# A change to a kernel

A Trainium2 kernel in Tile. Each change is traced through the code before it is run; then its result is given, and at the end why.

## The inputs

From the reference program:

~~~python
D_MODEL = 1024
BATCH = 1
SEQ = 512
DEPTH = 1
BRANCH_WIDTH = D_MODEL // 2
N_BRANCH = 3
HGRN_KEY = 128
HGRN_VAL = 128
HGRN_HEADS = BRANCH_WIDTH // HGRN_KEY
HGRN_CHUNK = 64
LB_FLOOR = 1e-30
CONV_K = 3
SG_CHUNK = 128
SG_GROUPS = 4
SG_GROUP_DIM = BRANCH_WIDTH // SG_GROUPS
D_FF = 4 * D_MODEL
NORM_EPS = 1e-6
LN_EPS = 1e-5
IN_COLS = 9 * BRANCH_WIDTH + N_BRANCH * D_MODEL
kernel_name = 'hybrid_hgrn2_shortconv_spatialgate_block'
_first_inputs = setup_inputs
_narrow_inputs = setup_inputs
_drawn_inputs = setup_inputs
def setup_inputs(seed: int = 0) -> dict:
    key = jax.random.key(seed)
    ks = jax.random.split(key, 17)
    W, D = BRANCH_WIDTH, D_MODEL
    nrm = jax.random.normal
    f32 = jnp.float32
    return {
        'x': nrm(ks[0], (BATCH, SEQ, D), f32),
        'w_in': nrm(ks[1], (DEPTH, D, IN_COLS), f32) * D ** -0.5,
        'g_mix': 1.0 + 0.01 * nrm(ks[2], (DEPTH, D), f32),
        'lower_bounds': 0.1 * nrm(ks[3], (DEPTH, W), f32),
        'g_hgrn_out': 1.0 + 0.01 * nrm(ks[4], (DEPTH, W), f32),
        'w_conv': nrm(ks[5], (DEPTH, CONV_K, W), f32) * CONV_K ** -0.5,
        'sg_ln_g': 1.0 + 0.01 * nrm(ks[6], (DEPTH, W), f32),
        'sg_ln_b': 0.01 * nrm(ks[7], (DEPTH, W), f32),
        'w_sg': nrm(ks[8], (DEPTH, SG_GROUPS, SG_CHUNK, SG_CHUNK), f32) * SG_CHUNK ** -0.5,
        'b_sg': 1.0 + 0.01 * nrm(ks[9], (DEPTH, SG_GROUPS, SG_CHUNK), f32),
        'w_branch': nrm(ks[10], (DEPTH, N_BRANCH, W, D), f32) * W ** -0.5,
        'w_o': nrm(ks[11], (DEPTH, D, D), f32) * D ** -0.5,
        'g_ffn': 1.0 + 0.01 * nrm(ks[12], (DEPTH, D), f32),
        'w_ff1': nrm(ks[13], (DEPTH, D, D_FF), f32) * D ** -0.5,
        'w_ff2': nrm(ks[14], (DEPTH, D_FF, D), f32) * D_FF ** -0.5,
        'g_final': 1.0 + 0.01 * nrm(ks[15], (D,), f32),
    }
def setup_inputs(seed=0):
    import zlib
    import numpy as np
    out = dict(_first_inputs(seed))
    spreads = {}
    factors = {'g_mix': 14.915,
     'g_hgrn_out': 64.0,
     'sg_ln_g': 64.0,
     'sg_ln_b': 64.0,
     'b_sg': 64.0,
     'g_ffn': 56.992,
     'g_final': 32.634}
    for name, (base, spread) in spreads.items():
        noise = np.random.default_rng([zlib.crc32(name.encode()), seed]).standard_normal(out[name].shape)
        drawn = base * np.exp(spread * noise) if base else spread * noise
        out[name] = __import__('jax').numpy.asarray(drawn.astype(out[name].dtype))
    for name, factor in factors.items():
        out[name] = (out[name] * factor).astype(out[name].dtype)
    return out
def setup_inputs(seed=0):
    out = dict(_narrow_inputs(seed))
    wider = {'g_hgrn_out': 12.0,
     'sg_ln_g': 12.0,
     'sg_ln_b': 12.0,
     'b_sg': 12.0,
     'g_ffn': 6.5,
     'g_final': 6.39}
    for name, times in wider.items():
        mean = out[name].mean()
        out[name] = (mean + times * (out[name] - mean)).astype(out[name].dtype)
    return out
def setup_inputs(seed=0):
    import zlib
    import numpy as np
    out = dict(_drawn_inputs(seed))
    spreads = {}
    factors = {'g_hgrn_out': 35.166, 'sg_ln_g': 2.914, 'sg_ln_b': 2.935}
    for name, (base, spread) in spreads.items():
        noise = np.random.default_rng([zlib.crc32(name.encode()), seed]).standard_normal(out[name].shape)
        drawn = base * np.exp(spread * noise) if base else spread * noise
        out[name] = __import__('jax').numpy.asarray(drawn.astype(out[name].dtype))
    for name, factor in factors.items():
        out[name] = (out[name] * factor).astype(out[name].dtype)
    return out
~~~

## The kernel

This version passes the check below. Lines that stand in the diff are not repeated here, as marked.

~~~python
from contextlib import ExitStack
import concourse.bass as bass
import concourse.tile as tile
from concourse import mybir
from concourse._compat import with_exitstack
F32 = mybir.dt.float32
F32R = mybir.dt.float32r
U8 = mybir.dt.uint8
AF = mybir.ActivationFunctionType
ALU = mybir.AluOpType
P = 128
S = 512
D = 1024
KD = D // P
BW = 512
NH = 4
DFF = 4096
NF = DFF // P
GF = 4
NG = NF // GF
EPS = 1e-6
# ... lines 22 to 27 stand in the diff
@with_exitstack
def trunk_kernel(ctx: ExitStack, tc, xT, w_f, w_t, w_bc, w_a, w_o, w_1, w_2, vecs, rows, w_sg, cst, lmask, out):
    nc = tc.nc
# ... lines 31 to 38 stand in the diff
        uid[0] += 1
        return f"{s}_{uid[0]}"
    def ct(shape, name, dt=F32):
        return cp.tile(shape, dt, name=name, tag=name)
    def xslot(i, dt):
        return rp.tile([P, S], dt, tag=f"x{i}", name=nm("x"))
    def zslot(i, dt):
        return rp.tile([P, S], dt, tag=f"z{i}", name=nm("z"))
    def hslot(i, dt):
# ... lines 48 to 55 stand in the diff
        return e.tensor_tensor(out=o, in0=a, in1=b, op=op)
    def raw():
        return wp.tile([P, 2 * S], F32, tag="raw", name=nm("raw"))
    def split(src, hi, lo):
        act.activation(hi, src, AF.Copy)
        tt(dve, lo, src, f(hi), ALU.subtract)
    def load_w(dram):
        r = raw()
        nc.sync.dma_start(r, dram)
        hi = wp.tile([P, 2 * S], F32R, tag="wh", name=nm("wh"))
        lo = wp.tile([P, 2 * S], F32R, tag="wl", name=nm("wl"))
        split(r, hi, lo)
        return hi, lo
    def mm3(o, lh, ll, rh, rl, start, stop):
        pe.matmul(o, lh, rh, start=start, stop=False)
        pe.matmul(o, lh, rl, start=False, stop=False)
        pe.matmul(o, ll, rh, start=False, stop=stop)
# ... lines 73 to 399 stand in the diff
        hi = xslot(2 * d2, F32R)
        lo = xslot(2 * d2 + 1, F32R)
        act.activation(hi, x2[d2], AF.Copy, scale=g)
        dve.scalar_tensor_tensor(out=lo, in0=x2[d2], scalar=g, in1=f(hi), op0=ALU.mult, op1=ALU.subtract)
        x2h.append(hi)
        x2l.append(lo)
# ... lines 406 to 412 stand in the diff
        ws = [load(i) for i in range(n)]
        accs = [acc() for _ in range(n)]
        for i in range(n):
            for k in range(KD - 1):
                mm3(accs[i], ws[i][0][:, cs(k)], ws[i][1][:, cs(k)], *rhs(k), k == 0, False)
        for i in range(n):
            k = KD - 1
            mm3(accs[i], ws[i][0][:, cs(k)], ws[i][1][:, cs(k)], *rhs(k), False, True)
            done(i, accs[i])
    def full(i, load, rhs, done):
        w = load(i)
        a = acc()
        for k in range(KD):
            mm3(a, w[0][:, cs(k)], w[1][:, cs(k)], *rhs(k), k == 0, k == KD - 1)
        done(i, a)
    ld_o = lambda i: load_w(w_o[i])
    staggered(2, ld_o, lambda k: mg[k], residual)
    for d2 in range(2, KD):
        full(d2, ld_o, lambda k: mg[k], residual)
    rstd2 = ct([P, 4], "rstd2")
    r2b = ct([P, S], "rb2")
# ... lines 434 to 446 stand in the diff
        hi, lo = zslot(s0, F32R), zslot(s0 + 1, F32R)
        split(t, hi, lo)
        hid[i] = (hi, lo)
    ld_1 = lambda i: load_w(w_1[i])
    def load_2(i):
        r = raw()
        nc.sync.dma_start(r, w_2[i])
        s0 = (i % 6) * 2
        hi, lo = hslot(s0, F32R), hslot(s0 + 1, F32R)
        split(r, hi, lo)
        return hi, lo
    def ff1(g):
        i0 = g * GF
        if g == 0:
            staggered(2, ld_1, lambda k: (x2h[k], x2l[k]), ff1_done)
            i0 += 2
        for i in range(i0, (g + 1) * GF):
            full(i, ld_1, lambda k: (x2h[k], x2l[k]), ff1_done)
    def ff2(g):
        w2 = [load_2(g * GF + i) for i in range(GF)]
        for d in range(KD):
            a = acc()
            for i in range(GF):
                hh, hl = hid[g * GF + i]
                mm3(a, w2[i][0][:, cs(d)], w2[i][1][:, cs(d)], hh, hl, i == 0, i == GF - 1)
            tt(dve, x2[d], x2[d], a, ALU.add)
    def ff2_last(g):
        w2 = [load_2(g * GF + i) for i in range(GF)]
# ... lines 475 to 481 stand in the diff
                    hh, hl = hid[g * GF + i]
                    mm3(a[:, :n2], w2[i][0][:, cs(d)], w2[i][1][:, cs(d)], hh[:, tk], hl[:, tk], i == 0, i == GF - 1)
                xv = x2[d][:, tk]
                tt(dve, xv, xv, a[:, :n2], ALU.add)
# ... lines 486 to 500 stand in the diff
                nc.sync.dma_start(out[d, :, tk], xv)
    for g in range(NG):
        ff1(g)
        if g >= 1:
            ff2(g - 1)
    ff2_last(NG - 1)
def _prepare(inp):
    import numpy as np
    a = {n: np.asarray(v) for n, v in inp.items()}
    w_in = a["w_in"][0]
    blk = w_in.reshape(KD, P, 60, P).transpose(2, 1, 0, 3).reshape(60, P, D)
    w_f = np.concatenate([blk[0:8], blk[12:16], blk[16:32], blk[36:]], axis=0)
    tok = w_in.reshape(4, 2, P, 15, BW).transpose(3, 0, 2, 1, 4).reshape(15, 4, P, 2 * BW)
# ... lines 514 to 520 stand in the diff
        return v.reshape(-1, P).T
    conv = a["w_conv"][0].reshape(3, 4, P).transpose(2, 1, 0).reshape(P, 12)
    vecs = np.concatenate([col(a["g_mix"][0]), col(a["lower_bounds"][0]), col(a["g_hgrn_out"][0]), conv,
                           col(a["g_ffn"][0]), col(a["g_final"]), col(a["sg_ln_g"][0]), col(a["sg_ln_b"][0])], axis=1)
    rows = a["b_sg"][0].reshape(1, -1)
    w_sg = a["w_sg"][0].transpose(2, 0, 1).reshape(P, 4 * P)
    i = np.arange(P)
    cst = np.concatenate([np.eye(P), i[:, None] <= i[None, :]], axis=1).astype(np.float32)
    s, t = i[:, None], i[None, :]
    ms = [(s <= t) & (s // 2 == t // 2)]
    for m in (2, 4, 8, 16, 32, 64):
        ms.append((s // (2 * m) == t // (2 * m)) & (s % (2 * m) < m) & (t % (2 * m) >= m))
    lmask = np.concatenate(ms, axis=1).astype(np.float32)
    return dict(xT=a["x"][0].T.reshape(KD, P, S), w_f=w_f, w_t=w_t, w_bc=w_bc, w_a=w_a, w_o=fm(a["w_o"][0], KD),
                w_1=fm(a["w_ff1"][0], NF), w_2=a["w_ff2"][0].reshape(NF, P, D), vecs=vecs, rows=rows, w_sg=w_sg,
                cst=cst, lmask=lmask)
def kernel(**inputs):
    import numpy as np
    import concourse.bacc as bacc
    from concourse.bass_utils import run_bass_kernel_spmd
    nc = bacc.Bacc("TRN2", target_bir_lowering=False, num_devices=1)
    arrays, args = {}, []
    for name, arr in _prepare(inputs).items():
        arr = np.ascontiguousarray(arr)
        arrays[name] = arr
        args.append(nc.dram_tensor(name, arr.shape, mybir.dt.from_np(arr.dtype), kind="ExternalInput").ap())
    args.append(nc.dram_tensor("out", (KD, P, S), F32, kind="ExternalOutput").ap())
    with tile.TileContext(nc) as tc:
        trunk_kernel(tc, *args)
    r = run_bass_kernel_spmd(nc, [arrays], core_ids=[0])
    o = np.asarray(r.results[0]["out"]).reshape(D, S)
    return np.ascontiguousarray(o.T).reshape(1, S, D)
~~~

## The check

Each version is built for the chip and then run in the instruction-level simulator with its race detector on. The run must end, and the outputs must be finite and agree with the reference within bounds. A version can fail by a data race, a semaphore race, a deadlock, NaN or inf, wrong values, a read of memory that it has not written, or a refusal by the build. The simulator fills memory that was never written with NaN and refuses most reads of bytes that still belong to an earlier tile. Tile gives a tile its slot at its first write; tiles of one tag take their slots in the order in which the code first writes them, while other ready work may be reordered; a deadlock over slots is found when the kernel is built.

## Change 1, to the kernel above

~~~diff
--- before.py
+++ after.py
@@ -22,6 +22,8 @@
 LN_EPS = 1e-5
 LB_FLOOR = 1e-30
 LOG_SHIFT = 50
+WARM = 9
+S0 = 9
 LN2 = 0.6931471805599453
 V_GMIX, V_LB, V_GH, V_CONV, V_GFFN, V_GFIN, V_LG, V_LB2, V_N = 0, 8, 12, 16, 28, 36, 44, 48, 52
 C_ID, C_TRI, C_N = 0, 128, 256
@@ -31,8 +33,7 @@
     cp = ctx.enter_context(tc.tile_pool(name="cp", bufs=1))
     wp = ctx.enter_context(tc.tile_pool(name="wp", bufs=3))
     rp = ctx.enter_context(tc.tile_pool(name="rp", bufs=1))
-    pa = ctx.enter_context(tc.tile_pool(name="pa", bufs=4, space=bass.MemoryType.PSUM))
-    px = ctx.enter_context(tc.tile_pool(name="px", bufs=4, space=bass.MemoryType.PSUM))
+    pa = ctx.enter_context(tc.tile_pool(name="pa", bufs=8, space=bass.MemoryType.PSUM))
     dve, act, pool, pe = nc.vector, nc.scalar, nc.gpsimd, nc.tensor
     uid = [0]
     def nm(s):
@@ -48,8 +49,6 @@
         return rp.tile([P, 2 * S], dt, tag=f"h{i}", name=nm("h"))
     def acc():
         return pa.tile([P, S], F32, tag="acc", name=nm("acc"))
-    def aux():
-        return px.tile([P, S], F32, tag="aux", name=nm("aux"))
     def f(ap):
         return ap.bitcast(F32)
     def tt(e, o, a, b, op):
@@ -73,327 +72,521 @@
     def cs(k, n=P):
         return slice(k * n, (k + 1) * n)
     vec = ct([P, V_N], "vec")
-    nc.gpsimd.dma_start(vec, vecs)
-    ones = ct([P, P], "ones")
-    pool.memset(ones, 1.0)
-    xh, xl = [], []
-    sq_tot = ct([P, S], "sq_tot")
-    wt0 = []
-    for k in range(KD):
-        r = raw()
-        xr, wr = r[:, :S], r[:, S:]
-        nc.sync.dma_start(xr, xT[k])
-        nc.sync.dma_start(wr, w_t[0, k // 2, :, cs(k % 2, S)])
-        hi = xslot(2 * k, F32R)
-        lo = xslot(2 * k + 1, F32R)
-        g = vec[:, V_GMIX + k:V_GMIX + k + 1]
-        act.activation(hi, xr, AF.Copy, scale=g)
-        dve.scalar_tensor_tensor(out=lo, in0=xr, scalar=g, in1=f(hi), op0=ALU.mult, op1=ALU.subtract)
-        wh = wp.tile([P, S], F32R, tag="wh", name=nm("wh"))
-        wl = wp.tile([P, S], F32R, tag="wl", name=nm("wl"))
-        split(wr, wh, wl)
-        wt0.append((wh, wl))
-        if k == 0:
-            act.activation(sq_tot, xr, AF.Square)
-        else:
-            sq = wp.tile([P, S], F32, tag="tmp", name=nm("sq"), bufs=6)
-            act.activation(sq, xr, AF.Square)
-            tt(pool, sq_tot, sq_tot, sq, ALU.add)
-        xh.append(hi)
-        xl.append(lo)
-        if k == 0:
-            a4 = [acc() for _ in range(4)]
-        for t in range(4):
-            mm3(a4[t], hi[:, cs(t)], lo[:, cs(t)], wh, wl, k == 0, k == KD - 1)
     cons = ct([P, C_N], "cons")
-    nc.gpsimd.dma_start(cons, cst)
     ident = cons[:, C_ID:C_ID + P]
     tri = cons[:, C_TRI:C_TRI + P]
     lm = ct([P, 7 * P], "lm", U8)
-    lf = raw()
-    nc.gpsimd.dma_start(lf[:, :7 * P], lmask)
-    dve.tensor_copy(lm, lf[:, :7 * P])
     sgb = ct([P, S], "sgb")
-    nc.gpsimd.dma_start(sgb, rows.to_broadcast([P, S]))
     wsm = ct([P, 4 * P], "wsm")
-    nc.gpsimd.dma_start(wsm, w_sg)
-    lb = vec[:, V_LB:V_LB + 4]
-    s4 = [ct([P, 4], f"s4_{i}") for i in range(6)]
-    tt(dve, s4[0], lb, lb, ALU.subtract)
-    act.activation(s4[0], s4[0], AF.Exp)
-    dve.reciprocal(s4[1], s4[0])
-    tt(dve, s4[0], s4[0], s4[1], ALU.mult)
-    tt(dve, s4[0], s4[0], s4[0], ALU.subtract)
-    lbs = s4[0]
-    cl = s4[1]
-    dve.tensor_scalar(out=cl, in0=lbs, scalar1=LB_FLOOR, scalar2=float(2.0 ** LOG_SHIFT), op0=ALU.max, op1=ALU.mult)
-    act.activation(cl, cl, AF.Ln)
-    dve.tensor_scalar(out=cl, in0=cl, scalar1=-LOG_SHIFT * LN2, scalar2=None, op0=ALU.add)
-    om = s4[2]
-    dve.tensor_scalar(out=om, in0=lbs, scalar1=-1.0, scalar2=1.0, op0=ALU.mult, op1=ALU.add)
-    al = s4[3]
-    act.activation(al, om, AF.Ln)
-    amc = s4[4]
-    tt(dve, amc, al, cl, ALU.subtract)
-    def rsqrt_cols(src_ps, n, inv, eps, name, dst=None):
-        a = wp.tile([P, 4], F32, tag="ra", name=nm("ra"))
-        s = wp.tile([P, 4], F32, tag="rs", name=nm("rs"))
-        r = dst if dst is not None else wp.tile([P, 4], F32, tag="rr", name=nm("rr"))
-        dve.tensor_scalar(out=a[:, :n], in0=src_ps, scalar1=inv, scalar2=eps, op0=ALU.mult, op1=ALU.add)
+    ones = ct([P, P], "ones")
+    one1 = ct([P, 1], "one1")
+    rstd = ct([P, 4], "rstd")
+    rb = ct([P, S], "rb")
+    rb2 = ct([P, S], "rb2")
+    def tmp(w=S):
+        return wp.tile([P, w], F32, tag="tmp", name=nm("tmp"), bufs=6)
+    def rsqrt_cols(src, n, inv, eps, dst):
+        a = wp.tile([P, 4], F32, tag="ra", name=nm("ra"), bufs=4)
+        s = wp.tile([P, 4], F32, tag="rs", name=nm("rs"), bufs=4)
+        r = dst
+        dve.tensor_scalar(out=a[:, :n], in0=src, scalar1=inv, scalar2=eps, op0=ALU.mult, op1=ALU.add)
         act.activation(s[:, :n], a[:, :n], AF.Sqrt)
         dve.reciprocal(r[:, :n], s[:, :n])
         tt(dve, s[:, :n], r[:, :n], r[:, :n], ALU.mult)
         tt(dve, s[:, :n], s[:, :n], a[:, :n], ALU.mult)
         dve.tensor_scalar(out=s[:, :n], in0=s[:, :n], scalar1=-0.5, scalar2=1.5, op0=ALU.mult, op1=ALU.add)
         tt(dve, r[:, :n], r[:, :n], s[:, :n], ALU.mult)
-        return r
+    def col4():
+        return wp.tile([P, 4], F32, tag="rr", name=nm("rr"), bufs=6)
     def col_sums(ps, src, n=4):
         for t in range(n):
             pe.matmul(ps[:, t:t + 1], src[:, cs(t)], ones[:, 0:1], start=True, stop=True)
-    def bcast(ps, cols, n=4):
-        dg = wp.tile([P, S], F32, tag="tmp", name=nm("dg"), bufs=6)
+    def diag(cols, n=4):
+        dg = tmp()
         for t in range(n):
             dve.tensor_scalar(out=dg[:, cs(t)], in0=ident, scalar1=cols[:, t:t + 1], scalar2=None, op0=ALU.mult)
+        return dg
+    def spread(ps, dg, n=4):
         for t in range(n):
             pe.matmul(ps[:, cs(t)], ones, dg[:, cs(t)], start=True, stop=True)
-    rstd = ct([P, 4], "rstd")
-    cps = aux()
-    col_sums(cps, sq_tot)
-    rsqrt_cols(cps[:, :4], 4, 1.0 / D, EPS, "r1", rstd)
-    rb = ct([P, S], "rb")
-    rb2 = ct([P, S], "rb2")
-    bps = aux()
-    bcast(bps, rstd)
-    act.activation(rb, bps, AF.Copy)
-    tt(pool, rb2, rb, rb, ALU.mult)
-    iv = ct([P, 4, BW], "iv")
-    for t in range(4):
-        act.activation(iv[:, t, :], a4[t], AF.Copy, scale=rstd[:, t:t + 1])
-    def proj(dram):
-        wh, wl = load_w(dram)
-        a = acc()
-        for k in range(KD):
-            mm3(a, wh[:, cs(k)], wl[:, cs(k)], xh[k], xl[k], k == 0, k == KD - 1)
-        return a
-    zt = [[(zslot((n * 4 + c) * 2, F32R), zslot((n * 4 + c) * 2 + 1, F32R)) for c in range(4)] for n in range(3)]
-    def lmk(i):
-        return lm[:, cs(i)].unsqueeze(1).to_broadcast([P, 4, P])
     def v4(ap):
         return ap.rearrange("p (b s) -> p b s", b=4)
-    def hgrn(h):
-        hs = [hslot((h % 2) * 6 + i, F32) for i in range(6)]
-        fp, t1, y, kk, qs, sg, A, go, QB, a256, a128, att = [hs[i // 2][:, cs(i % 2, S)] for i in range(12)]
-        a = proj(w_f[4 + h])
+    def vcol(i):
+        return vec[:, i:i + 1]
+    xh, xl = [], []
+    kk = [None] * NH
+    A = [None] * NH
+    iv = []
+    vln = []
+    heads = []
+    zt = [[None] * 4 for _ in range(3)]
+    part = {}
+    mg = []
+    s4 = [ct([P, 4], f"s4_{i}") for i in range(5)]
+    lbs, cl, om, al, amc = s4
+    units = []
+    pre, post = {}, {}
+    def at(table, slot, fn, *a):
+        table.setdefault(slot, []).append((fn, a))
+    def unit(src, mm, ev=None, n=2 * S):
+        units.append((src, n, mm, ev))
+        return len(units) - 1
+    def proj(j, ev):
+        def mm(w):
+            a = acc()
+            for k in range(KD):
+                mm3(a, w[0][:, cs(k)], w[1][:, cs(k)], xh[k], xl[k], k == 0, k == KD - 1)
+            return a
+        return unit(w_f[j], mm, ev)
+    def ev_f(h, a):
+        kk[h] = zslot(2 * h, F32)
+        A[h] = zslot(2 * h + 1, F32)
+        hs = [hslot(h * 4 + i, F32) for i in range(4)]
+        names = ("QA", "t1", "QB", "y", "q", "R", "go", "att")
+        d = {n: hs[i // 2][:, cs(i % 2, S)] for i, n in enumerate(names)}
+        heads.append(d)
+        fp = d["QA"]
         tt(dve, fp, a, rb, ALU.mult)
-        act.activation(t1, fp, AF.Abs)
-        act.activation(t1, t1, AF.Exp, scale=-1.0)
-        act.activation(t1, t1, AF.Ln, bias=1.0)
-        dve.scalar_tensor_tensor(out=y, in0=fp, scalar=0.0, in1=t1, op0=ALU.min, op1=ALU.subtract)
-        act.activation(kk, fp, AF.Sigmoid, scale=-1.0)
-        pool.tensor_scalar(out=kk, in0=kk, scalar1=om[:, h:h + 1], scalar2=0.0, op0=ALU.mult, op1=ALU.add)
-        act.activation(t1, y, AF.Abs, bias=amc[:, h:h + 1])
-        act.activation(t1, t1, AF.Exp, scale=-1.0)
-        act.activation(t1, t1, AF.Ln, bias=1.0)
-        dve.tensor_scalar(out=y, in0=y, scalar1=al[:, h:h + 1], scalar2=cl[:, h:h + 1], op0=ALU.add, op1=ALU.max)
-        tt(dve, A, y, t1, ALU.add)
-        a = proj(w_f[h])
-        tt(dve, qs, a, rb, ALU.mult)
-        act.activation(sg, qs, AF.Sigmoid)
-        tt(pool, qs, qs, sg, ALU.mult)
-        a = proj(w_f[8 + h])
-        tt(dve, go, a, rb, ALU.mult)
-        act.activation(go, go, AF.Sigmoid)
-        return dict(h=h, k=kk, q=qs, A=A, R=sg, go=go, QA=fp, QB=QB, a256=a256, a128=a128[:, :256], att=att, t1=t1, y=y)
-    def hgrn_mix(d):
-        h, kk, qs, A, R = d["h"], d["k"], d["q"], d["A"], d["R"]
-        att = d["att"]
-        pool.memset(att, 0.0)
-        def halves(ap, m):
-            v = ap.rearrange("p (b two m) -> p b two m", two=2, m=m)
-            return v[:, :, 0, :], v[:, :, 1, :]
-        def level_ps(lh, rh, mi):
-            ps = aux()
+        act.activation(kk[h], fp, AF.Sigmoid, scale=-1.0)
+        act.activation(d["t1"], fp, AF.Abs)
+        pool.memset(d["att"], 0.0)
+    def ev_q(h, a):
+        d = heads[h]
+        tt(dve, d["q"], a, rb, ALU.mult)
+    def q_silu():
+        for d in heads:
+            act.activation(d["R"], d["q"], AF.Sigmoid)
+            tt(pool, d["q"], d["q"], d["R"], ALU.mult)
+            pool.memset(d["R"], 0.0)
+    def ev_go(h, a):
+        tt(dve, heads[h]["go"], a, rb, ALU.mult)
+    def go_sig():
+        for d in heads:
+            act.activation(d["go"], d["go"], AF.Sigmoid)
+    def bounds():
+        lb = vec[:, V_LB:V_LB + 4]
+        tt(dve, lbs, lb, lb, ALU.subtract)
+        act.activation(lbs, lbs, AF.Exp)
+        dve.reciprocal(cl, lbs)
+        tt(dve, lbs, lbs, cl, ALU.mult)
+        tt(dve, lbs, lbs, lbs, ALU.subtract)
+        dve.tensor_scalar(out=cl, in0=lbs, scalar1=LB_FLOOR, scalar2=float(2.0 ** LOG_SHIFT), op0=ALU.max, op1=ALU.mult)
+        dve.tensor_scalar(out=om, in0=lbs, scalar1=-1.0, scalar2=1.0, op0=ALU.mult, op1=ALU.add)
+    def bounds2():
+        act.activation(cl, cl, AF.Ln)
+        act.activation(al, om, AF.Ln)
+        dve.tensor_scalar(out=cl, in0=cl, scalar1=-LOG_SHIFT * LN2, scalar2=None, op0=ALU.add)
+        tt(dve, amc, al, cl, ALU.subtract)
+    def keys():
+        for h in range(NH):
+            pool.tensor_scalar(out=kk[h], in0=kk[h], scalar1=om[:, h:h + 1], scalar2=0.0, op0=ALU.mult, op1=ALU.add)
+    def softplus():
+        for d in heads:
+            act.activation(d["t1"], d["t1"], AF.Exp, scale=-1.0)
+    def softplus2():
+        for d in heads:
+            act.activation(d["t1"], d["t1"], AF.Ln, bias=1.0)
+    def decay1():
+        for h, d in enumerate(heads):
+            dve.scalar_tensor_tensor(out=d["y"], in0=d["QA"], scalar=0.0, in1=d["t1"], op0=ALU.min, op1=ALU.subtract)
+            act.activation(d["t1"], d["y"], AF.Abs, bias=amc[:, h:h + 1])
+    def decay2():
+        for h, d in enumerate(heads):
+            dve.tensor_scalar(out=d["y"], in0=d["y"], scalar1=al[:, h:h + 1], scalar2=cl[:, h:h + 1], op0=ALU.add, op1=ALU.max)
+            tt(dve, A[h], d["y"], d["t1"], ALU.add)
+    def halves(ap, m):
+        v = ap.rearrange("p (b two m) -> p b two m", two=2, m=m)
+        if m == 1:
+            v = v[:, :, :, 0]
+            return v[:, :, 0], v[:, :, 1]
+        return v[:, :, 0, :], v[:, :, 1, :]
+    def prep(pair, l):
+        m = 2 ** l
+        for h in pair:
+            d = heads[h]
+            e = d["t1"]
+            af, as_ = halves(A[h], m)
+            rf, _ = halves(d["R"], m)
+            if l == 0:
+                act.activation(e[:, :256], as_, AF.Exp, scale=0.5)
+            else:
+                ef, es = halves(e, m)
+                act.activation(ef, rf, AF.Exp)
+                act.activation(es, as_, AF.Exp)
+            nb = S // (2 * m)
+            if m < 256:
+                at_, rt_ = (as_, af) if m == 1 else (as_[:, :, m - 1:m].to_broadcast([P, nb, m]),
+                                                     af[:, :, m - 1:m].to_broadcast([P, nb, m]))
+                tt(pool, rf, rf, at_, ALU.add)
+                tt(pool, as_, as_, rt_, ALU.add)
+        for h in pair:
+            d = heads[h]
+            e = d["t1"]
+            qk = d["QA"] if l % 2 == 0 else d["QB"]
+            kf, ks = halves(kk[h], m)
+            qf, qs = halves(d["q"], m)
+            of, os = halves(qk, m)
+            if l == 0:
+                dve.reciprocal(e[:, 256:], e[:, :256])
+                tt(dve, os, qs, e[:, :256], ALU.mult)
+                tt(dve, of, qf, e[:, 256:], ALU.mult)
+                nf, ns = halves(d["QB"], 1)
+                tt(dve, nf, kf, e[:, :256], ALU.mult)
+                tt(dve, ns, ks, e[:, 256:], ALU.mult)
+            else:
+                ef, es = halves(e, m)
+                tt(dve, of, ef, kf, ALU.mult)
+                tt(dve, os, es, qs, ALU.mult)
+    def level(pair, l):
+        m = 2 ** l
+        for h in pair:
+            d = heads[h]
+            qk = d["QA"] if l % 2 == 0 else d["QB"]
+            kl = d["QB"] if l == 0 else qk
+            ps = acc()
+            d["ps"] = ps
+            if m <= 64:
+                for b in range(4):
+                    pe.matmul(ps[:, cs(b)], kl[:, cs(b)], qk[:, cs(b)], start=True, stop=True)
+            elif m == 128:
+                for j in range(2):
+                    pe.matmul(ps[:, cs(j)], qk[:, cs(2 * j)], qk[:, cs(2 * j + 1)], start=True, stop=True)
+            else:
+                for j in range(2):
+                    pe.matmul(ps[:, cs(j, 256)], qk[:, cs(j)], qk[:, 256:], start=True, stop=True)
+    def take(pair, l):
+        m = 2 ** l
+        for h in pair:
+            d = heads[h]
+            ps = d["ps"]
+            if m <= 64:
+                mk = lm[:, cs(l)].unsqueeze(1).to_broadcast([P, 4, P])
+                dve.copy_predicated(v4(d["att"]), mk, v4(ps))
+            elif m == 128:
+                act.activation(d["y"][:, :256], ps[:, :256], AF.Copy)
+            else:
+                act.activation(d["R"], ps, AF.Copy)
+    def mix(pair):
+        for h in pair:
+            d = heads[h]
+            o = acc()
+            d["ps"] = o
             for b in range(4):
-                pe.matmul(ps[:, cs(b)], lh[:, cs(b)], rh[:, cs(b)], start=True, stop=True)
-            dve.copy_predicated(v4(att), lmk(mi), v4(ps))
-        EX = d["t1"]
-        E, Ei = EX[:, :256], EX[:, 256:]
-        a0, a1 = (v[:, :, 0] for v in halves(A, 1))
-        act.activation(E, a1, AF.Exp, scale=0.5)
-        dve.reciprocal(Ei, E)
-        q0, q1 = (v[:, :, 0] for v in halves(qs, 1))
-        k0, k1 = (v[:, :, 0] for v in halves(kk, 1))
-        Q0, Q1 = (v[:, :, 0] for v in halves(d["QA"], 1))
-        K0, K1 = (v[:, :, 0] for v in halves(d["QB"], 1))
-        tt(dve, Q1, q1, E, ALU.mult)
-        tt(dve, Q0, q0, Ei, ALU.mult)
-        tt(dve, K0, k0, E, ALU.mult)
-        tt(dve, K1, k1, Ei, ALU.mult)
-        level_ps(d["QB"], d["QA"], 0)
-        pool.memset(R, 0.0)
-        m = 1
-        li = 1
-        EXs = [d["t1"], d["y"]]
-        QKs = [d["QA"], d["QB"]]
-        while m < 256:
-            Af, As = halves(A, m)
-            Rf, _ = halves(R, m)
-            nb = S // (2 * m)
-            tt(pool, Rf, Rf, As[:, :, m - 1:m].to_broadcast([P, nb, m]), ALU.add)
-            tt(pool, As, As, Af[:, :, m - 1:m].to_broadcast([P, nb, m]), ALU.add)
-            m *= 2
-            EX = EXs[li % 2]
-            QK = QKs[li % 2]
-            _, As = halves(A, m)
-            Rf, _ = halves(R, m)
-            Ef, Es = halves(EX, m)
-            act.activation(Ef, Rf, AF.Exp)
-            act.activation(Es, As, AF.Exp)
-            kf, _ = halves(kk, m)
-            _, q2 = halves(qs, m)
-            Kf, Qs = halves(QK, m)
-            tt(dve, Kf, Ef, kf, ALU.mult)
-            tt(dve, Qs, Es, q2, ALU.mult)
-            if m <= 64:
-                level_ps(QK, QK, li)
-            elif m == 128:
-                ps = aux()
-                for j in range(2):
-                    pe.matmul(ps[:, cs(j)], QK[:, cs(2 * j)], QK[:, cs(2 * j + 1)], start=True, stop=True)
-                act.activation(d["a128"], ps[:, :256], AF.Copy)
-            else:
-                ps = aux()
-                for j in range(2):
-                    pe.matmul(ps[:, cs(j, 256)], QK[:, cs(j)], QK[:, 256:], start=True, stop=True)
-                act.activation(d["a256"], ps, AF.Copy)
-            li += 1
-        o = aux()
-        def v(b):
-            return iv[:, b, cs(h)]
-        for b in range(4):
-            pe.matmul(o[:, cs(b)], v(b), att[:, cs(b)], start=b == 0, stop=False)
-        for j in range(2):
-            pe.matmul(o[:, cs(2 * j + 1)], v(2 * j), d["a128"][:, cs(j)], start=False, stop=False)
-        for j in range(2):
-            pe.matmul(o[:, 256:], v(j), d["a256"][:, cs(j, 256)], start=False, stop=j == 1)
-        sq = d["QA"]
-        act.activation(sq, o, AF.Square)
-        c = aux()
-        col_sums(c, sq)
-        r = rsqrt_cols(c[:, :4], 4, 1.0 / P, EPS, "rh")
-        bp = aux()
-        bcast(bp, r)
-        t = d["t1"]
-        dve.scalar_tensor_tensor(out=t, in0=o, scalar=vec[:, V_GH + h:V_GH + h + 1], in1=d["go"], op0=ALU.mult, op1=ALU.mult)
-        tt(dve, t, t, bp, ALU.mult)
-        hi, lo = zt[0][h]
-        split(t, hi, lo)
-    def conv(c):
-        tl = [wp.tile([P, S + 2], F32, tag="tmp", name=nm("cz"), bufs=6),
-              wp.tile([P, S], F32, tag="tmp", name=nm("cy"), bufs=6)]
-        z, y = tl
-        wc = [vec[:, V_CONV + 3 * c + i:V_CONV + 3 * c + i + 1] for i in range(3)]
+                pe.matmul(o[:, cs(b)], iv[b][:, cs(h)], d["att"][:, cs(b)], start=b == 0, stop=False)
+            for j in range(2):
+                pe.matmul(o[:, cs(2 * j + 1)], iv[2 * j][:, cs(h)], d["y"][:, cs(j)], start=False, stop=False)
+            for j in range(2):
+                pe.matmul(o[:, 256:], iv[j][:, cs(h)], d["R"][:, cs(j, 256)], start=False, stop=j == 1)
+    def mix_take(pair):
+        for h in pair:
+            d = heads[h]
+            act.activation(d["QA"], d["ps"], AF.Square)
+            act.activation(d["QB"], d["ps"], AF.Copy)
+    def head_ss(pair):
+        for h in pair:
+            d = heads[h]
+            d["ps"] = acc()
+            col_sums(d["ps"], d["QA"])
+    def head_norm(pair):
+        for h in pair:
+            d = heads[h]
+            r = col4()
+            rsqrt_cols(d["ps"][:, :4], 4, 1.0 / P, EPS, r)
+            d["dg"] = diag(r)
+            dve.scalar_tensor_tensor(out=d["t1"], in0=d["QB"], scalar=vcol(V_GH + h), in1=d["go"], op0=ALU.mult, op1=ALU.mult)
+    def head_spread(pair):
+        for h in pair:
+            d = heads[h]
+            d["ps"] = acc()
+            spread(d["ps"], d["dg"])
+    def head_out(pair):
+        for h in pair:
+            d = heads[h]
+            tt(dve, d["t1"], d["t1"], d["ps"], ALU.mult)
+            zt[0][h] = (zslot(2 * h, F32R), zslot(2 * h + 1, F32R))
+            split(d["t1"], *zt[0][h])
+    def v_mm(j):
+        def mm(w):
+            if j == 0:
+                part["v"] = [acc() for _ in range(4)]
+            a4 = part["v"]
+            for k2 in range(2):
+                k = 2 * j + k2
+                for t in range(4):
+                    mm3(a4[t], xh[k][:, cs(t)], xl[k][:, cs(t)], w[0][:, cs(k2, S)], w[1][:, cs(k2, S)], k == 0, k == KD - 1)
+        return mm
+    def ev_v(_):
+        for t in range(4):
+            vt = zslot(8 + t, F32)
+            act.activation(vt, part["v"][t], AF.Copy, scale=rstd[:, t:t + 1])
+            vln.append(vt)
+    def v_gelu():
+        for t in range(4):
+            act.activation(vln[t], vln[t], AF.Gelu_apprx_tanh)
+    st = ct([P, 4, 6], "bnst")
+    mv = ct([P, 4, 2], "bnmv")
+    def v_stats():
+        for t in range(4):
+            dve.bn_stats(st[:, t, :], vln[t])
+            dve.bn_aggr(mv[:, t, :], st[:, t, :])
+    def v_norm():
+        r = col4()
+        rsqrt_cols(mv[:, :, 1], 4, 1.0, LN_EPS, r)
+        for t in range(4):
+            dve.tensor_scalar(out=vln[t], in0=vln[t], scalar1=mv[:, t, 0:1], scalar2=r[:, t:t + 1], op0=ALU.subtract, op1=ALU.mult)
+    us = []
+    def ev_u(g, a):
+        u = zslot(16 + 2 * g, F32)
+        us.append(u)
+        tt(dve, u, a, rb, ALU.mult)
+    def u_gelu():
+        for u in us:
+            act.activation(u, u, AF.Gelu_apprx_tanh)
+    def sg_rows():
+        w4 = wsm.rearrange("p (g t) -> p g t", g=4)
+        tt(pool, w4, w4, tri.unsqueeze(1).to_broadcast([P, 4, P]), ALU.mult)
+    def sg_rowsum():
+        rs = acc()
+        part["rs"] = rs
+        for g in range(4):
+            pe.matmul(rs[:, cs(g)], ones, wsm[:, cs(g)], start=True, stop=True)
+    def sg_bias():
+        for g in range(4):
+            dve.scalar_tensor_tensor(out=sgb[:, cs(g)], in0=part["rs"][:, cs(g)], scalar=vcol(V_LB2 + g), in1=sgb[:, cs(g)], op0=ALU.mult, op1=ALU.add)
+    def sg_mm(g):
+        ps = acc()
+        part["sg"] = ps
+        for n in range(4):
+            pe.matmul(ps[:, cs(n)], vln[n][:, cs(g)], wsm[:, cs(g)], start=True, stop=True)
+    def sg_out(g):
+        sv = tmp()
+        dve.scalar_tensor_tensor(out=v4(sv), in0=v4(part["sg"]), scalar=vcol(V_LG + g),
+                                 in1=sgb[:, cs(g)].unsqueeze(1).to_broadcast([P, 4, P]), op0=ALU.mult, op1=ALU.add)
+        tt(pool, sv, sv, us[g], ALU.mult)
+        part["sv", g] = sv
+    def sg_split(g):
+        zt[2][g] = (zslot(16 + 2 * g, F32R), zslot(17 + 2 * g, F32R))
+        split(part["sv", g], *zt[2][g])
+    def ev_cg(c, a):
+        y = tmp()
+        part["cy"] = y
+        tt(dve, y, a, rb2, ALU.mult)
+    def ev_xc(c, a):
+        z = tmp(S + 2)
         pool.memset(z[:, 0:2], 0.0)
-        a = proj(w_f[16 + c])
-        tt(dve, y, a, rb2, ALU.mult)
-        a = proj(w_f[20 + c])
-        tt(dve, z[:, 2:], a, y, ALU.mult)
-        y = wp.tile([P, S], F32, tag="tmp", name=nm("cy"), bufs=6)
-        pool.tensor_scalar(out=y, in0=z[:, 0:S], scalar1=wc[0], scalar2=0.0, op0=ALU.mult, op1=ALU.add)
+        tt(dve, z[:, 2:], a, part["cy"], ALU.mult)
+        y = tmp()
+        wc = [vcol(V_CONV + 3 * c + i) for i in range(3)]
+        act.activation(y, z[:, 0:S], AF.Copy, scale=wc[0])
         dve.scalar_tensor_tensor(out=y, in0=z[:, 1:S + 1], scalar=wc[1], in1=y, op0=ALU.mult, op1=ALU.add)
         dve.scalar_tensor_tensor(out=y, in0=z[:, 2:S + 2], scalar=wc[2], in1=y, op0=ALU.mult, op1=ALU.add)
         tt(pool, y, y, rb, ALU.mult)
-        a = proj(w_f[12 + c])
-        zz = z[:, :S]
-        tt(dve, zz, a, y, ALU.mult)
-        hi, lo = zt[1][c]
-        split(zz, hi, lo)
-    vln = ct([P, 4, BW], "vln")
-    wsm4 = wsm.rearrange("p (g t) -> p g t", g=4)
-    tt(pool, wsm4, wsm4, tri.unsqueeze(1).to_broadcast([P, 4, P]), ALU.mult)
-    def sg_values():
+        part["cz"] = y
+    def ev_bg(c, a):
+        y = part["cz"]
+        tt(dve, y, a, y, ALU.mult)
+        zt[1][c] = (zslot(8 + 2 * c, F32R), zslot(9 + 2 * c, F32R))
+        split(y, *zt[1][c])
+    def ev_gate(d, n, a):
+        g = tmp()
+        part[n] = g
+        tt(dve, g, a, rb, ALU.mult)
+        act.activation(g, g, AF.Sigmoid)
+    def branch(w, o0, n):
+        a = acc()
+        for k in range(4):
+            mm3(a, w[0][:, o0 + k * P:o0 + (k + 1) * P], w[1][:, o0 + k * P:o0 + (k + 1) * P],
+                zt[n][k][0], zt[n][k][1], k == 0, k == 3)
+        return a
+    def ev_bc(d, a):
+        for i, n in enumerate((1, 2)):
+            tt(dve, part[n], a[i], part[n], ALU.mult)
+        tt(pool, part[1], part[1], part[2], ALU.add)
+    def ev_a(d, a):
+        tt(dve, part[0], a, part[0], ALU.mult)
+        tt(dve, part[0], part[0], part[1], ALU.add)
+        mt = hslot(d, F32R)
+        split(part[0], mt[:, :S], mt[:, S:])
+        mg.append((mt[:, :S], mt[:, S:]))
+    for h in range(NH):
+        proj(4 + h, lambda a, h=h: ev_f(h, a))
+    for h in range(NH):
+        proj(h, lambda a, h=h: ev_q(h, a))
+    for j in range(4):
+        unit(w_t[1, j], v_mm(j), ev_v if j == 3 else None)
+    for g in range(4):
+        proj(24 + g, lambda a, g=g: ev_u(g, a))
+    for h in range(NH):
+        proj(8 + h, lambda a, h=h: ev_go(h, a))
+    for c in range(4):
+        proj(16 + c, lambda a, c=c: ev_cg(c, a))
+        proj(20 + c, lambda a, c=c: ev_xc(c, a))
+        proj(12 + c, lambda a, c=c: ev_bg(c, a))
+    for d in range(KD):
+        for n in (1, 2, 0):
+            proj(28 + n * KD + d, lambda a, d=d, n=n: ev_gate(d, n, a))
+        unit(w_bc[d], lambda w: (branch(w, 0, 1), branch(w, S, 2)), lambda a, d=d: ev_bc(d, a))
+        unit(w_a[d], lambda w: branch(w, 0, 0), lambda a, d=d: ev_a(d, a), S)
+    at(pre, 3, sg_rows)
+    at(post, 4, sg_rowsum)
+    at(pre, 6, sg_bias)
+    at(pre, 4, bounds)
+    at(pre, 4, softplus)
+    at(pre, 5, bounds2)
+    at(pre, 5, softplus2)
+    at(pre, 5, keys)
+    at(pre, 5, decay1)
+    at(pre, 6, softplus)
+    at(pre, 6, softplus2)
+    at(pre, 7, decay2)
+    at(pre, 8, q_silu)
+    pairs = ((0, 1), (2, 3))
+    for p in range(2):
+        for l in range(9):
+            s0 = S0 + 2 * l + p
+            at(post, s0 + 1, level, pairs[p], l)
+            at(pre, s0 + 2, take, pairs[p], l)
+            at(pre, s0, prep, pairs[p], l)
+        s0 = S0 + 18 + p
+        at(post, s0, mix, pairs[p])
+        at(pre, s0 + 1, mix_take, pairs[p])
+        at(post, s0 + 1, head_ss, pairs[p])
+        at(pre, s0 + 2, head_norm, pairs[p])
+        at(post, s0 + 2, head_spread, pairs[p])
+        at(pre, s0 + 3, head_out, pairs[p])
+    at(pre, 14, v_gelu)
+    at(pre, 15, v_stats)
+    at(pre, 17, u_gelu)
+    at(pre, 17, v_norm)
+    for g in range(4):
+        at(post, 17 + g, sg_mm, g)
+        at(pre, 18 + g, sg_out, g)
+        at(pre, 19 + g, sg_split, g)
+    at(pre, 21, go_sig)
+    raws, ws = {}, {}
+    def issue(i):
+        src, n, _, _ = units[i]
+        r = raw()
+        nc.sync.dma_start(r[:, :n], src)
+        raws[i] = r
+    def split_hi(i):
+        n = units[i][1]
+        hi = wp.tile([P, 2 * S], F32R, tag="wh", name=nm("wh"))
+        lo = wp.tile([P, 2 * S], F32R, tag="wl", name=nm("wl"))
+        act.activation(hi[:, :n], raws[i][:, :n], AF.Copy)
+        ws[i] = (hi, lo)
+    def split_lo(i):
+        n = units[i][1]
+        hi, lo = ws[i]
+        tt(dve, lo[:, :n], raws.pop(i)[:, :n], f(hi[:, :n]), ALU.subtract)
+    with tc.manual_schedule():
+        dve.memset(ones, 1.0)
+        act.activation(one1, ones[:, 0:1], AF.Copy)
+        nc.scalar.dma_start(vec, vecs)
+        warm = acc()
+        for i in range(WARM):
+            pe.matmul(warm[:, :P], ones, ones, start=True, stop=True)
+        xr = [zslot(k, F32) for k in range(KD)]
+        rw = []
+        for k in range(KD):
+            nc.sync.dma_start(xr[k], xT[k])
+            if k % 2 == 0:
+                rw.append(raw() if k < 6 else hslot(0, F32))
+            nc.sync.dma_start(rw[-1][:, cs(k % 2, S)], w_t[0, k // 2, :, cs(k % 2, S)])
+        nc.sync.dma_start(cons, cst)
+        lf = hslot(1, F32)
+        nc.sync.dma_start(lf[:, :7 * P], lmask)
+        nc.sync.dma_start(sgb, rows.to_broadcast([P, S]))
+        nc.sync.dma_start(wsm, w_sg)
+        sq_tot = tmp()
         a4 = [acc() for _ in range(4)]
-        for kk in range(4):
-            wh, wl = load_w(w_t[1, kk])
-            for k2 in range(2):
-                k = 2 * kk + k2
+        iw = []
+        for k in range(KD + 1):
+            if k < KD:
+                hi = xslot(2 * k, F32R)
+                lo = xslot(2 * k + 1, F32R)
+                xh.append(hi)
+                xl.append(lo)
+                g = vcol(V_GMIX + k)
+                if k % 2 == 0:
+                    wh = wp.tile([P, 2 * S], F32R, tag="wh", name=nm("wh"))
+                    wl = wp.tile([P, 2 * S], F32R, tag="wl", name=nm("wl"))
+                c = cs(k % 2, S)
+                iw.append((wh[:, c], wl[:, c]))
+                act.activation(hi, xr[k], AF.Copy, scale=g)
+                act.activation(wh[:, c], rw[k // 2][:, c], AF.Copy)
+                dve.scalar_tensor_tensor(out=lo, in0=xr[k], scalar=g, in1=f(hi), op0=ALU.mult, op1=ALU.subtract)
+                tt(dve, wl[:, c], rw[k // 2][:, c], f(wh[:, c]), ALU.subtract)
+                if k == 0:
+                    act.activation(sq_tot, xr[k], AF.Square)
+                else:
+                    sq = tmp()
+                    act.activation(sq, xr[k], AF.Square)
+                    tt(pool, sq_tot, sq_tot, sq, ALU.add)
+            if k == KD:
+                cps = acc()
+                col_sums(cps, sq_tot)
+                rsqrt_cols(cps[:, :4], 4, 1.0 / D, EPS, rstd)
+                dg = diag(rstd)
+            j = k - 1
+            if j < 0:
+                continue
+            hi, lo = xh[j], xl[j]
+            wh_, wl_ = iw[j]
+            for rnd in range(3):
                 for t in range(4):
-                    mm3(a4[t], xh[k][:, cs(t)], xl[k][:, cs(t)], wh[:, cs(k2, S)], wl[:, cs(k2, S)], k == 0, k == KD - 1)
+                    lh = (hi, hi, lo)[rnd][:, cs(t)]
+                    rh = (wh_, wl_, wh_)[rnd]
+                    pe.matmul(a4[t], lh, rh, start=j == 0 and rnd == 0, stop=j == KD - 1 and rnd == 2)
+            if j == 3:
+                issue(0)
+            if j == 5:
+                issue(1)
+                split_hi(0)
+                split_lo(0)
+            if j == 6:
+                issue(2)
+        issue(3)
+        bps = acc()
+        spread(bps, dg)
+        dve.tensor_copy(lm, lf[:, :7 * P])
         for t in range(4):
-            vt = vln[:, t, :]
-            act.activation(vt, a4[t], AF.Gelu_apprx_tanh, scale=rstd[:, t:t + 1])
-        st = ct([P, 4, 6], "bnst")
-        mv = ct([P, 4, 2], "bnmv")
-        for t in range(4):
-            dve.bn_stats(st[:, t, :], vln[:, t, :])
-            dve.bn_aggr(mv[:, t, :], st[:, t, :])
-        r = rsqrt_cols(mv[:, :, 1], 4, 1.0, LN_EPS, "rl")
-        for t in range(4):
-            vt = vln[:, t, :]
-            dve.tensor_scalar(out=vt, in0=vt, scalar1=mv[:, t, 0:1], scalar2=r[:, t:t + 1], op0=ALU.subtract, op1=ALU.mult)
-        rs = aux()
-        for g in range(4):
-            pe.matmul(rs[:, cs(g)], ones, wsm[:, cs(g)], start=True, stop=True)
-        for g in range(4):
-            b = vec[:, V_LB2 + g:V_LB2 + g + 1]
-            dve.scalar_tensor_tensor(out=sgb[:, cs(g)], in0=rs[:, cs(g)], scalar=b, in1=sgb[:, cs(g)], op0=ALU.mult, op1=ALU.add)
-    def sg_out(g):
-        a = proj(w_f[24 + g])
-        u = wp.tile([P, S], F32, tag="tmp", name=nm("su"), bufs=6)
-        tt(dve, u, a, rb, ALU.mult)
-        act.activation(u, u, AF.Gelu_apprx_tanh)
-        ps = aux()
-        for n in range(4):
-            pe.matmul(ps[:, cs(n)], vln[:, n, cs(g)], wsm[:, cs(g)], start=True, stop=True)
-        sv = wp.tile([P, S], F32, tag="tmp", name=nm("sv"), bufs=6)
-        dve.scalar_tensor_tensor(out=v4(sv), in0=v4(ps), scalar=vec[:, V_LG + g:V_LG + g + 1],
-                                 in1=sgb[:, cs(g)].unsqueeze(1).to_broadcast([P, 4, P]), op0=ALU.mult, op1=ALU.add)
-        tt(pool, sv, sv, u, ALU.mult)
-        hi, lo = zt[2][g]
-        split(sv, hi, lo)
-    pend = []
-    for h in range(NH):
-        pend.append(hgrn(h))
-        if h >= 1:
-            hgrn_mix(pend[h - 1])
-    sg_values()
-    hgrn_mix(pend[3])
-    for c in range(4):
-        conv(c)
-    for g in range(4):
-        sg_out(g)
-    mg = []
-    wa = None
-    for d in range(KD):
-        gt = [wp.tile([P, S], F32, tag="tmp", name=nm("g"), bufs=6) for i in range(3)]
-        order = (1, 2, 0)
-        for i, n in enumerate(order):
-            a = proj(w_f[28 + n * KD + d])
-            tt(dve, gt[i], a, rb, ALU.mult)
-            act.activation(gt[i], gt[i], AF.Sigmoid)
-        wbc = load_w(w_bc[d])
-        if d % 2 == 0:
-            wa = load_w(w_a[d // 2])
-        for i, n in enumerate(order):
-            wh, wl = wa if n == 0 else wbc
-            o0 = (d % 2) * S if n == 0 else (n - 1) * S
-            a = acc()
-            for k in range(4):
-                mm3(a, wh[:, o0 + k * P:o0 + (k + 1) * P], wl[:, o0 + k * P:o0 + (k + 1) * P],
-                    zt[n][k][0], zt[n][k][1], k == 0, k == 3)
-            tt(dve, gt[i], a, gt[i], ALU.mult)
-        tt(pool, gt[0], gt[0], gt[1], ALU.add)
-        tt(dve, gt[2], gt[0], gt[2], ALU.add)
-        mt = hslot(d, F32R)
-        split(gt[2], mt[:, :S], mt[:, S:])
-        mg.append((mt[:, :S], mt[:, S:]))
+            vt = zslot(12 + t, F32)
+            act.activation(vt, a4[t], AF.Copy, scale=rstd[:, t:t + 1])
+            iv.append(vt)
+        act.activation(rb, bps, AF.Copy)
+        tt(pool, rb2, rb, rb, ALU.mult)
+        split_hi(1)
+        split_lo(1)
+        last = None
+        for i in range(len(units)):
+            if i + 4 < len(units):
+                issue(i + 4)
+            if i + 2 < len(units):
+                split_hi(i + 2)
+            if last is not None and last[0] is not None:
+                last[0](last[1])
+            hooks = pre.get(i, [])
+            for fn, a in hooks:
+                if fn is take:
+                    fn(*a)
+            if i + 2 < len(units):
+                split_lo(i + 2)
+            for fn, a in hooks:
+                if fn is not take:
+                    fn(*a)
+            _, _, mm, ev = units[i]
+            last = (ev, mm(ws.pop(i)))
+            for fn, a in post.get(i, []):
+                fn(*a)
+        last[0](last[1])
     x2 = []
     for k in range(KD):
         t = zslot(k, F32)
         nc.sync.dma_start(t, xT[k])
         x2.append(t)
     x2h, x2l = [], []
-    sq2 = ct([P, S], "sq_tot")
+    sq2 = ct([P, S], "sgb")
     def residual(d2, a):
         tt(dve, x2[d2], x2[d2], a, ALU.add)
         g = vec[:, V_GFFN + d2:V_GFFN + d2 + 1]
@@ -406,7 +599,7 @@
         if d2 == 0:
             act.activation(sq2, x2[d2], AF.Square)
         else:
-            sq = wp.tile([P, S], F32, tag="tmp", name=nm("sq"), bufs=6)
+            sq = tmp()
             act.activation(sq, x2[d2], AF.Square)
             tt(pool, sq2, sq2, sq, ALU.add)
     def staggered(n, load, rhs, done):
@@ -434,13 +627,13 @@
     hid = {}
     def ff1_done(i, a):
         if i == 0:
-            c = aux()
+            c = acc()
             col_sums(c, sq2)
-            rsqrt_cols(c[:, :4], 4, 1.0 / D, EPS, "r2", rstd2)
-            b = aux()
-            bcast(b, rstd2)
+            rsqrt_cols(c[:, :4], 4, 1.0 / D, EPS, rstd2)
+            b = acc()
+            spread(b, diag(rstd2))
             act.activation(r2b, b, AF.Copy)
-        t = wp.tile([P, S], F32, tag="tmp", name=nm("fr"), bufs=6)
+        t = tmp()
         dve.scalar_tensor_tensor(out=t, in0=a, scalar=0.0, in1=r2b, op0=ALU.max, op1=ALU.mult)
         act.activation(t, t, AF.Square)
         s0 = 8 + (i // GF % 2) * 8 + (i % GF) * 2
@@ -475,7 +668,7 @@
         n2 = S // 2
         for half in range(2):
             tk = slice(half * n2, (half + 1) * n2)
-            tot = wp.tile([P, n2], F32, tag="tmp", name=nm("ft"), bufs=6)
+            tot = tmp()[:, :n2]
             for d in range(KD):
                 a = acc()
                 for i in range(GF):
@@ -486,15 +679,16 @@
                 if d == 0:
                     act.activation(tot, xv, AF.Square)
                 else:
-                    sq = wp.tile([P, S], F32, tag="tmp", name=nm("sq"), bufs=6)
+                    sq = tmp()
                     act.activation(sq[:, :n2], xv, AF.Square)
                     tt(pool, tot, tot, sq[:, :n2], ALU.add)
                 act.activation(xv, xv, AF.Copy, scale=vec[:, V_GFIN + d:V_GFIN + d + 1])
-            c = aux()
+            c = acc()
             col_sums(c, tot, 2)
-            r = rsqrt_cols(c[:, :2], 2, 1.0 / D, EPS, "rf")
-            b = aux()
-            bcast(b, r, 2)
+            r = col4()
+            rsqrt_cols(c[:, :2], 2, 1.0 / D, EPS, r)
+            b = acc()
+            spread(b, diag(r, 2), 2)
             for d in range(KD):
                 xv = x2[d][:, tk]
                 tt(dve, xv, xv, b[:, :n2], ALU.mult)
@@ -514,7 +708,7 @@
     w_t = np.stack([tok[2], tok[8]])
     wb = a["w_branch"][0].reshape(3, 4, P, KD, P).transpose(3, 0, 2, 1, 4).reshape(KD, 3, P, BW)
     w_bc = np.concatenate([wb[:, 1], wb[:, 2]], axis=2)
-    w_a = np.concatenate([wb[0::2, 0], wb[1::2, 0]], axis=2)
+    w_a = wb[:, 0]
     def fm(w, n):
         return w.reshape(KD, P, n, P).transpose(2, 1, 0, 3).reshape(n, P, D)
     def col(v):
~~~

### Trace

1. Hunks in order.
- Constants: `WARM = 9`, `S0 = 9`.
- Pools: `pa` 4→8 slots, `px` and `aux()` dropped, so 8 PSUM banks under tag `acc`.
- Large hunk: the trunk becomes a list `units` with `pre`/`post` hook tables inside `tc.manual_schedule()`. Tags touched are `raw`, `wh`, `wl`, `tmp`, `ra/rs/rr`, `x*`, `z*` and `h0..h15`; `iv`, `vln`, `sq_tot` leave `cp`; `sq2` takes tag `sgb`.
- Later hunks: `aux()`→`acc()`, `bcast`→`spread(diag)`, `rsqrt_cols` takes a destination, `tmp()` replaces inline tiles.
- `_prepare`: `w_a = wb[:, 0]`, shape (8, 128, 512).

2. Space. `cp` in bytes: vec 224, cons 1024, lm 896, sgb/wsm/rb/rb2 8192, ones 512, the small tiles about 384; 11232 in all. `wp`: raw/wh/wl 9·4096 = 36864, tmp 6·2080 = 12480, ra/rs/rr 14·32 = 448; 49792. `rp`: x 16·2048, z 24·2048, h 16·4096; 147456. The sum is 208480. The Trainium skill's SBUF page gives about 208 KiB usable, so it fits by about 4,350. The old sum, with 12 h slots, `iv`, `vln` and `sq_tot`, was about 210336, so usage falls.

3. Unit numbering: f 0–3, q 4–7, v 8–11, u 12–15, go 16–19, conv 20–31 (cg, xc, bg per c), then five per d from 32 (gates 1, 2, 0, bc, a). The evacuation of unit i runs in trip i+1, before that trip's hooks, through `last[0](last[1])`. For v units 8–10 `ev` is None and `last[0] is not None` skips it.

4. Do `raw` slots deadlock? The prologue holds raws for k = 0, 2, 4; k = 6 uses `hslot(0)`. `issue(0)` is at j = 3 (k = 4), after the reads of rw[0] at k = 0, 1. `issue(1)` at k = 6 follows the last rw[1] read at k = 3; `issue(2)` at k = 7 follows rw[2]'s at k = 5. `issue(3)` reuses unit 0's raw, read at j = 5. Trip 0: `issue(4)` sees 2 and 3 live. A middle trip i sees i+2 and i+3 live, since i+1 was popped in trip i-1. Three slots suffice; the last trips issue nothing.

5. Do `wh`/`wl`? At k = 6 the fourth pair needs k = 0's, whose matmuls (j = 0, 1) were written at k = 1, 2. `split_hi(0)` at j = 5 follows j = 2, 3. In trip i, `split_hi(i + 2)` sees only i and i+1 live, as i-1's matmuls precede it. Closed.

6. PSUM. Prologue: warm, a4 (4), cps, bps: 7 at most. At unit 8 `part["v"]` takes 4 banks until `ev_v` in trip 12. At post 10 `level(pair0, 0)` takes 2, released by `take` at pre 11; at post 11 pair1 takes 2: 6. Trip 28: unit 1, pair1 `mix` 2, pair0 `head_ss` 2: 5. Trip 29: unit, pair0 spread 2, pair1 sums 2: 5. bc units take 2. Eight is never exceeded by tiles whose release lies later in the code.

7. `tmp`, six slots. Trips 18–22: `sv` for g and g-1, plus cy, z, cz at trip 22. Trip 30: cy and two `dg`. From trip 33: three gates. `dg` of pair 0 is made at pre 29 and read at post 29. No wait is met by a later-written reader.

8. Is the gate chain ordered? `ev_f(3)` runs in trip 4 before `bounds, softplus`. Pre 5 is `bounds2, softplus2, keys, decay1`, so `amc`, `om` and `t1` exist. Pre 6: `sg_bias, softplus, softplus2` on |y+amc|. Pre 7: `decay2` writes A. Pre 8: `q_silu` follows `ev_q(3)` in the same trip, then zeroes R. Pre 9: first `prep`. The order reproduces the old arithmetic.

9. Does `prep` keep the scan? Old: exponent at m, then update with m, then doubling. New at l = 0: `e[:, :256]` from A, then `rf += as_`, `as_ += af`. At l = 1 exponents use m = 2 and then update with m = 2; at l = 8 `if m < 256` skips. `halves` at m = 1 returns 256-wide 2-D views, so the shapes match `e[:, :256]`. At l = 0 QA holds q and QB holds k; `level` uses `kl = QB`. Level 1 writes QB at pre 11, after the level-0 matmul at post 10. Same formulas.

10. Can single `t1`, `y`, `R` be clobbered? `y` is last read in `decay2`, then receives the m = 128 block at `take` l = 7 (pre 25/26). `R` is read in `prep` l = 8 (pre 25/26) and overwritten by `take` l = 8 (pre 27/28); `mix` reads both at post 27/28. `take` is called before other hooks, as the loop selects it first, so `d["ps"]` is read before any reassignment. `go_sig` at 21 follows `ev_go(3)` in trip 20 and precedes `head_norm` at 29. Closed.

11. z aliases. 0–7: xr, then kk/A in trips 1–4, then zt[0] at pre 30/31 after the last `prep` at 26. 8–11: vln until post 20; zt[1][0] is written in trip 23, zt[1][1] in trip 26. 12–15: iv; zt[1][2] takes 12, 13 in trip 29, and its evacuation stands before hooks. Is iv still wanted? `mix` for pair 1 is post 28, one trip earlier. The margin is one trip, but it holds. 14, 15 go in trip 32. 16–23: us read in `sg_out(g)` at pre 18+g; the split is at pre 19+g.

12. h aliases. rw[3] and lf (`h0`, `h1`) are read in the prologue; heads take them in trip 1. `mg` takes h0–h7 from trip 37, heads end at pre 31. Tag `sgb`: last sgb read at `sg_out(3)`; `sq2` comes after.

13. v path: evacuated in 12, gelu 14, stats 15, norm 17, matmul post 17. `u_gelu` at 17 follows `ev_u(3)` in trip 16. wsm is masked at pre 3, summed at post 4, biased at pre 6. The conv keeps rb2, rb and the three taps; z's two pad columns are written by `pool.memset(z[:, 0:2], 0.0)`.

14. Legality. No pool instruction names a PSUM tile: `tt(pool, ...)` operands are SBUF throughout. DMA touches no PSUM. The Trainium skill's PSUM page lets a matmul without the first flag overwrite where bits are clear, and `mix` opens its bank once with `start=b == 0`, then uses disjoint or accumulating columns. Each open group, a4 included, owns its bank. `w_a[d]` is 512 wide, matching `n = S` and `branch(w, 0, 0)`.

15. Tail: ff1's two staggered banks plus c and b make 4; `tot`, `sq` and `dg` fit six. `tmp()[:, :n2]` and `col4()` are written before their reads.

16. Weighing: every suspicion closes. The riskiest access is zt[1][2] over iv[0], iv[1], closed by `at(post, s0, mix, pairs[p])` with s0 = 28 against trip 29. The remaining risk is the behaviour of `manual_schedule`, which no printed line shows. The forecast is a pass.

Verdict before the run: it passes the check (chance of passing: 86 in 100).

### Result

The version passed the check.

## Why change 1 passed

A near version deadlocked:

~~~text
DeadlockException: Deadlock detected!
Tile raw_293_1984 (needed by I-1985, InstDMACopy from kernel.py::465) is waiting for a slot of tag 'raw' of pool 'wp' (bufs=3); all of that tag's slots are held by raw_268_1818, raw_275_1867, raw_283_1922.
Tile z_286_1928 (needed by I-1930, InstActivation from kernel.py::58) is waiting for a slot of tag 'z12' of pool 'rp' (bufs=1); all of that tag's slots are held by z_62_348.
If the tiles on a line above must be live at the same time, raise bufs= for their tag or give some of them another tag.
  line 728, in kernel: with tile.TileContext(nc) as tc:
~~~

From that version to this one (the hunks that bear on the fault; 3 others are left out):

~~~diff
--- before.py
+++ after.py
@@ -24,4 +24,5 @@
 LOG_SHIFT = 50
 WARM = 9
+S0 = 9
 LN2 = 0.6931471805599453
 V_GMIX, V_LB, V_GH, V_CONV, V_GFFN, V_GFIN, V_LG, V_LB2, V_N = 0, 8, 12, 16, 28, 36, 44, 48, 52
@@ -427,21 +431,22 @@
     at(post, 4, sg_rowsum)
     at(pre, 6, sg_bias)
-    at(pre, 8, bounds)
-    at(pre, 8, softplus)
-    at(pre, 9, bounds2)
-    at(pre, 9, softplus2)
-    at(pre, 9, keys)
-    at(pre, 9, decay1)
-    at(pre, 10, softplus)
-    at(pre, 10, softplus2)
-    at(pre, 10, decay2)
+    at(pre, 4, bounds)
+    at(pre, 4, softplus)
+    at(pre, 5, bounds2)
+    at(pre, 5, softplus2)
+    at(pre, 5, keys)
+    at(pre, 5, decay1)
+    at(pre, 6, softplus)
+    at(pre, 6, softplus2)
+    at(pre, 7, decay2)
+    at(pre, 8, q_silu)
     pairs = ((0, 1), (2, 3))
     for p in range(2):
         for l in range(9):
-            s0 = 11 + 2 * l + p
+            s0 = S0 + 2 * l + p
             at(post, s0 + 1, level, pairs[p], l)
             at(pre, s0 + 2, take, pairs[p], l)
             at(pre, s0, prep, pairs[p], l)
-        s0 = 11 + 18 + p
+        s0 = S0 + 18 + p
         at(post, s0, mix, pairs[p])
         at(pre, s0 + 1, mix_take, pairs[p])
~~~

The tightest place is z12 and z13. They hold `iv[0]` and `iv[1]`, which `mix` reads through `iv[b][:, cs(h)]`, and `ev_bg(2)` takes the same slots for `zt[1][2]`. Unit 28 is that `bg`, so `last[0](last[1])` evacuates it in trip 29, ahead of that trip's hooks.

With `S0 = 9`, `s0 = S0 + 18 + p` puts `mix` at post 27 and post 28, both before that write.

The near version had `s0 = 11 + 18 + p`, so `mix` fell at post 29 and 30, after the write. Its message matches: `z_286_1928`, needed by an activation at `split`'s line, waits for tag `z12`, held by `z_62_348`. Counted in the printed code, the 62nd `nm` call names `iv[0]`. That `mix` also needs `take` at level 8, which ACT runs at pre 29 and pre 30, behind the blocked activation. ACT waits for PE and PE for ACT. The three live `raw` tiles and the waiting DMA likely follow from the stalled splits.

The deciding rule, from the code and the message, is that under `tc.manual_schedule()` a one-slot tag's last reader must neither be written behind the next tile's first write on the same engine nor need work that is. That engines keep the written order there is likely; no printed line states it. By the same arithmetic S0 = 10 would put pair 1's `mix` at post 29, too late (not run).

The trace in hindsight. The forecast was right. Step 11 decided it: "`mix` for pair 1 is post 28, one trip earlier" against the write in trip 29. Those are the slots the near version deadlocked on.

One byte total is off. Step 2's old total, "about 210336", recounts to 210368: 29664 in `cp`, 49632 in `wp` and 131072 in `rp`. The new total of 208480 recounts correctly, so usage still falls. The trip, bank and slot counts of the other steps recount as stated, except two first writes, which are what take a slot. In step 11 the `A` tiles are only requested in trips 1–4 and are first written by `decay2` at pre 7. In step 12 `h1` is first written by `decay1` at pre 5, not in trip 1. Both still come after the prologue's last reads, so neither conclusion changes.

Step 16 left the behaviour of `manual_schedule` open. The run settles that this order builds and gives values within bounds in the simulator; the chip is not run.

To carry over. When software-pipelined stages share one-slot tags under a fixed written order, list for each reused slot the trip of its last read and of the next tile's first write, including evacuations that run ahead of the same trip's hooks. Recheck that margin whenever a start offset such as `S0` moves.
